# A change to a kernel

A Trainium2 kernel in raw Bass. Each change is traced through the code before it is run; then its result is given, and at the end why.

## The inputs

From the reference program:

~~~python
D_MODEL = 2048
BATCH = 1
SEQ = 256
DEPTH = 1
CHUNK = 64
N_MIXERS = 2
N_RWKV = (DEPTH + N_MIXERS - 1) // N_MIXERS
N_MAMBA = DEPTH // N_MIXERS
RWKV_HEAD = 64
RWKV_HEADS = D_MODEL // RWKV_HEAD
LORA_DECAY = 96
LORA_ICLR = 96
LORA_VALUE = 64
LORA_GATE = 256
GN_EPS = 64e-5
SSM_INNER = 2 * D_MODEL
SSM_HEAD = 64
SSM_HEADS = SSM_INNER // SSM_HEAD
SSM_GROUPS = 8
SSM_HPG = SSM_HEADS // SSM_GROUPS
SSM_STATE = 128
SSM_CONV = 4
SSM_BC = SSM_GROUPS * SSM_STATE
SSM_CONV_DIM = SSM_INNER + 2 * SSM_BC
SSM_PROJ = SSM_INNER + SSM_CONV_DIM + SSM_HEADS
FFN_HIDDEN = 5504
FFN_CONV = 3
RMS_EPS = 1e-6
N_MOD = 6
PLE_DIM = 256
ATTN_WIDTH = D_MODEL // 2
CONV_WIDTH = D_MODEL - ATTN_WIDTH
HEAD_DIM = 64
N_Q_HEADS = ATTN_WIDTH // HEAD_DIM
N_KV_HEADS = 4
GQA_GROUP = N_Q_HEADS // N_KV_HEADS
KV_WIDTH = N_KV_HEADS * HEAD_DIM
WINDOW = 128
BLOCK = 128
ROT_DIM = HEAD_DIM // 4
ROPE_THETA = 500000.0
CONV_K = 3
CONV_GROUPS = 16
EPS = 1e-6
NEG_INF = -1e30
def setup_inputs(seed=0):
    out = dict(first_inputs(seed))
    for name, value in second_inputs(seed + 1).items():
        if name != "x":
            out[name + "_2"] = value
    return out
def setup_inputs(seed=0):
    import zlib
    import numpy as np
    out = dict(_drawn_inputs(seed))
    spreads = {}
    factors = {'rwkv_w1': 4.282,
     'rwkv_w2': 4.278,
     'rwkv_a0': 3.441,
     'rwkv_ln_b': 8.0,
     'ffn_conv_b': 8.0,
     'norm_gain_2': 4.23,
     'q_norm_gain_2': 200.0,
     'k_norm_gain_2': 200.0,
     'attn_sinks_2': 64.0,
     'ple_gate_norm_gain_2': 198.5,
     'b_ple_gate_2': 200.0,
     'ple_norm_gain_2': 200.0,
     'w_ple_gate_2': 2.954}
    for name, (base, spread) in spreads.items():
        noise = np.random.default_rng([zlib.crc32(name.encode()), seed]).standard_normal(out[name].shape)
        drawn = base * np.exp(spread * noise) if base else spread * noise
        out[name] = jnp.asarray(drawn.astype(out[name].dtype))
    for name, factor in factors.items():
        out[name] = (out[name] * factor).astype(out[name].dtype)
    return out
~~~

## The kernel

This version passes the check below. Parts that the changes do not touch are left out, as marked.

~~~python
from math import exp
import numpy as np
import concourse.bass as bass
from concourse import mybir
from concourse.alu_op_type import AluOpType as ALU
ACT = mybir.ActivationFunctionType
F32 = mybir.dt.float32
F32R = mybir.dt.float32r
P = 128
T = 256
D = 2048
KT = D // P
HID = 5504
HT = HID // P
CH = 64
NC = T // CH
KB = 1024
OUT_ORDER = [0, 1, 2, 3, 4, 5, 6, 8, 9, 10, 11, 12, 13, 14, 7, 15]
PRM = {}
_n = 0
for _name, _w in (
    ("c", 16), ("nmpre", 16), ("nmpost", 16), ("nfpre", 16), ("nfpost", 16), ("mu", 96), ("a0", 16),
# ... lines 23 to 28 left out
NPRM = _n
CST = {}
# ... lines 31 to 37 left out
NCST = _n
# ... lines 39 to 44 left out
def constants():
    k = np.zeros((P, NCST), np.float32)
    i = np.arange(P)[:, None]
    j = np.arange(P)[None, :]
    put = lambda n, a: k.__setitem__((slice(None), slice(CST[n], CST[n] + a.shape[1])), a)
    put("idn", (i == j).astype(np.float32))
    put("one", np.ones((P, P), np.float32))
# ... lines 52 to 66 left out
def constants2():
# ... lines 68 to 85 left out
    t = np.arange(P)[None, :]
    own = np.where(q >= t, np.float32(0), np.float32(-1e30))
    prev = np.where(t > q, np.float32(0), np.float32(-1e30))
    k[:, CST2["m0"]:CST2["m0"] + P] = own
    k[:, CST2["m1"]:CST2["m1"] + T] = np.concatenate([prev, own], axis=1)
    return k
class Op:
    __slots__ = ("fn", "waits", "marked", "step", "sem", "val")
    def __init__(self, fn, waits, step):
        self.fn, self.waits, self.step, self.marked = fn, waits, step, False
        self.sem = self.val = None
class Queue:
    def __init__(self, nc, name):
        self.name, self.ops = name, []
        self.sems = [nc.alloc_semaphore(f"{name}_{i}") for i in range(4)]
    def add(self, fn, waits, step=1):
        flat = []
        stack = list(waits)
        while stack:
            w = stack.pop()
            if w is None:
                continue
            if isinstance(w, (list, tuple)):
                stack.extend(w)
            else:
                w.marked = True
                flat.append(w)
# ... lines 113 to 115 left out
    def aside(self, fn):
        self.ops.append(Op(fn, [], 0))
    def count(self):
        n = s = 0
        for op in self.ops:
            if op.sem is None and op.marked:
                n += 1
                if n > 16000:
                    n, s = 1, s + 1
                op.sem, op.val = self.sems[s], n
    def emit(self, eng):
        seen = {}
        for op in self.ops:
# ... lines 129 to 133 left out
            for n, (sem, val) in need.items():
                if seen.get(n, 0) < val:
                    eng.wait_ge(sem, val)
                    seen[n] = val
            if op.fn is None:
                continue
            i = op.fn(eng)
            if op.marked:
                i.then_inc(op.sem, op.step)
class Dma:
    def __init__(self, nc, name):
        self.sem, self.n = nc.alloc_semaphore(name), 0
    def start(self, q, out, in_, *waits):
        op = q.add(lambda e: e.dma_start(out, in_), waits, 16)
        self.n += 16
        op.sem, op.val, op.marked = self.sem, self.n, True
        return op
class Ring:
    def __init__(self, bufs):
        self.bufs, self.free, self.n = bufs, [[] for _ in bufs], 0
    def take(self):
        i = self.n % len(self.bufs)
        self.n += 1
        w = self.free[i]
        self.free[i] = []
        return self.bufs[i], w, self.free[i]
def interleave(*gens):
    live = list(gens)
    while live:
        for g in list(live):
            try:
                next(g)
            except StopIteration:
                live.remove(g)
def blend(slots, *parts):
    for _, i in sorted(((2 * s + 1) * slots // (2 * n), i) for i, (_, n) in enumerate(parts) for s in range(n)):
        next(parts[i][0])
    for g, _ in parts:
        assert next(g, parts) is parts
def drain(g):
    for _ in g:
        pass
def program(nc, d, out=None, stop=None, dbg=None):
    PE, V, S, G, SP = (Queue(nc, n) for n in ("pe", "dve", "act", "pool", "sp"))
    base = (nc.sbuf_base + 63) // 64 * 64
    top = nc.sbuf_usable_end
    def sb(name, shape, kb, dt=F32):
        off = base + int(kb * KB)
        size = 4 * int(np.prod(shape[1:]))
        assert off + size <= top, (name, off + size - top)
        return nc.alloc_sbuf_tensor_at(name, list(shape), dt, offset=off)
    bank = [nc.alloc_psum_tensor(f"bank{i}", [P, 512], F32) for i in range(8)]
    def mm(o, l, r, start, stop_, *w):
        return PE.add(lambda e: e.matmul(o, l, r, start=start, stop=stop_), w)
    def act(o, i, f, *w, bias=0.0, scale=1.0, accum=None):
        if accum is not None:
            return S.add(lambda e: e.activation(o, i, f, bias=bias, scale=scale, accum_out=accum), w)
        if f == ACT.Copy:
            return S.add(lambda e: e.activation(o, i, f, scale=scale), w)
        return S.add(lambda e: e.activation(o, i, f, bias=bias, scale=scale), w)
    def tt(q, o, a, b, op, *w):
        return q.add(lambda e: e.tensor_tensor(o, a, b, op), w)
    def stt(q, o, a, s, b, op0, op1, *w):
        return q.add(lambda e: e.scalar_tensor_tensor(o, a, s, b, op0, op1), w)
    def ts(q, o, a, s1, s2, op0, op1, *w):
        if op1 is None:
            return q.add(lambda e: e.tensor_scalar(o, a, s1, None, op0), w)
        return q.add(lambda e: e.tensor_scalar(o, a, s1, s2, op0, op1), w)
    def copy(q, o, a, *w):
        return q.add(lambda e: e.tensor_copy(o, a), w)
    def fill(q, o, val, *w):
        return q.add(lambda e: e.memset(o, val), w)
    spot = [0.0]
    def keep(name, shape, dt=F32):
        t = sb(name, shape, spot[0], dt)
        spot[0] += (4 * int(np.prod(shape[1:])) + 31) // 32 * 32 / KB
        return t
    prm, cst = keep("prm", [P, NPRM]), keep("cst", [P, NCST])
    mod, abt = keep("mod", [P, 96]), keep("abt", [P, 96])
    omka, gcol, sc16 = keep("omka", [P, 16]), keep("gcol", [P, 16]), keep("sc16", [P, 16])
    macc = sb("macc", [P, 512], spot[0])
    rs, sacc, lnt = keep("rs", [P, T]), keep("sacc", [P, T]), keep("lnt", [P, T])
    wk = [keep(f"wk{i}", [P, T]) for i in range(7)]
    NR, NH, NB = 8, 6, 4
    raw = [keep(f"raw{i}", [P, NB * P]) for i in range(NR)]
    whi = [keep(f"whi{i}", [P, NB * P], F32R) for i in range(NH)]
    wlo = [keep(f"wlo{i}", [P, NB * P], F32R) for i in range(NH)]
    R0 = spot[0]
    def pc(name, j=0, n=1):
        return prm[:, PRM[name] + j:PRM[name] + j + n]
    def cc(name, n=1, off=0):
        return cst[:, CST[name] + off:CST[name] + off + n]
    IDN, ONE, BON = cc("idn", P), cc("one", P), cc("bon", P)
    dprm, dcst = Dma(nc, "dprm"), Dma(nc, "dcst")
    tprm = dprm.start(SP, prm[:], d["prm"])
    tcst = dcst.start(SP, cst[:], d["cst"])
    class Stream:
        def __init__(self):
            self.items, self.ld, self.rel, self.at = [], [], [], 0
            self.hi, self.lo, self.nk, self.end, self.gen = [], [], [], [], []
            self.own, self.q, self.piece, self.delay = [], 0, NB, 0
            self.dma = [Dma(nc, f"dw{i}") for i in range(NR)]
        def plan(self, chunks, mods=()):
            b = [(d["ada"][s_, q, :, i * 512:(i + 1) * 512], (s_, q, i)) for s_, q in mods for i in range(KT)]
            self.items += [x for _, x in sorted([((i + 0.5) / len(chunks), x) for i, x in enumerate(chunks)] +
                                                [((i + 0.5) / len(b), x) for i, x in enumerate(b)], key=lambda y: y[0])]
        def load(self):
            n = len(self.ld)
            if n < min(self.at + NR, len(self.items)) and (n < NR or n - NR < len(self.own) and self.own[n - NR] not in later.live):
                src = self.items[n][0]
                self.ld.append(self.dma[n % NR].start(SP, raw[n % NR][:, :src.shape[1]], src, self.rel[n - NR] if n >= NR else None))
                return True
        def step(self):
            i = self.at
            while len(self.ld) <= i:
                if len(self.ld) >= NR:
                    later.finish(self.own[len(self.ld) - NR])
                self.load()
            while self.load():
                pass
            self.at += 1
            what = self.items[i][1]
            self.rel.append([])
            if isinstance(what, tuple):
                self.own.append(later.start(add_mod(raw[i % NR], self.ld[i], self.rel[i], *what)))
                return
            n = len(self.hi)
            self.nk.append(what)
            self.hi.append([])
            self.lo.append([])
            self.own.append(later.start(self.split(n, i)))
            self.gen.append(self.own[i])
        def split(self, n, i):
            used = self.end[n - NH] if n >= NH else None
            for _ in range(self.delay):
                yield
            for c in range(0, self.nk[n], self.piece):
                s_ = slice(c * P, min(c + self.piece, self.nk[n]) * P)
                r, h, l = raw[i % NR][:, s_], whi[n % NH][:, s_], wlo[n % NH][:, s_]
                th = act(h, r, ACT.Copy, self.ld[i], used)
                tl = tt(G if lo_on_pool(n) else V, l, r, h, ALU.subtract, th, used)
                self.hi[n].append(th)
                self.lo[n].append(tl)
                self.rel[i] += [th, tl]
                if s_.stop < self.nk[n] * P:
                    yield
        def block(self):
            i, q = len(self.end), self.q
            while len(self.hi) < i + NH and self.at < len(self.items):
                self.step()
            later.finish(self.gen[i])
            s_, p = slice(q * P, (q + 1) * P), q * len(self.hi[i]) // self.nk[i]
            return whi[i % NH][:, s_], wlo[i % NH][:, s_], self.hi[i][p], self.lo[i][p]
        def used(self, t):
            while self.load():
                pass
            self.q += 1
            if self.q == self.nk[len(self.end)]:
                self.q = 0
                self.end.append(t)
    def tiles(w, ns, kt):
        return [(w[n][:, k * P:min(k + NB, kt) * P], min(NB, kt - k)) for n in ns for k in range(0, kt, NB)]
    tmod, free, madd = {}, {i: None for i in range(8)}, {"bank": 7, "t": None, "free": None, "gen": None}
    def add_mod(b, td, rel, s_, q, i):
        for _ in range(W.delay):
            yield
        if i == 0:
            later.finish(madd["gen"])
        c = sc16[:, i:i + 1]
        if i == 0:
            t = ts(V, macc[:], b[:], c, None, ALU.mult, None, td, madd["free"])
        else:
            t = stt(V, macc[:], b[:], c, macc[:], ALU.mult, ALU.add, td, madd["t"])
        madd["t"] = t
        rel.append(t)
        if i == KT - 1:
            madd["gen"] = later.start(end_mod(s_, q))
    def end_mod(s_, q):
        t = madd["t"]
        for _ in range(4):
            yield
        n, c0 = madd["bank"], s_ * 16 + q * 4
        for i in range(4):
            m = mm(bank[n][:, i:i + 1], macc[:, i * P:(i + 1) * P], ONE[:, 0:1], True, True, t, free[n])
        madd["free"] = m
        tmod[s_, q] = free[n] = tt(V, mod[:, c0:c0 + 4], bank[n][:, 0:4], abt[:, c0:c0 + 4], ALU.add, m)
    class Later:
        def __init__(self):
            self.live = []
        def start(self, g):
            self.live.append(g)
            self.go([g])
            return g
        def finish(self, g):
            while g is not None and g in self.live:
                self.go([g])
        def go(self, gens):
            for g in list(gens):
                if next(g, self) is self:
                    self.live.remove(g)
        def tick(self):
            self.go(self.live)
        def flush(self):
            while self.live:
                self.tick()
    later = Later()
    share = [2]
    def lo_on_pool(i):
        return i % share[0] == 0
    W = Stream()
    def gemm(ps, free, ks, x2, x1, tx, done, step=2):
        for n, k in enumerate(ks):
            hi, lo, th, tl = W.block()
            w = [th, tx[k], free if n == 0 else None]
            if x2 is None:
                for i in range(2):
                    mm(ps[:, 0:T], hi, x1(k, i), n + i == 0, False, w if i == 0 else None)
                t = mm(ps[:, 0:T], lo, x1(k, 0), False, n == len(ks) - 1, tl)
            else:
                mm(ps[:, 0:512], hi, x2(k), n == 0, False, w)
                t = mm(ps[:, 0:T], lo, x1(k), False, n == len(ks) - 1, tl)
            W.used(t)
            if n % step == step - 1:
                yield
        done.append(t)
    def add_halves(o, ps, t, *w):
        a = act(o, ps[:, 0:T], ACT.Copy, t, *w)
        return tt(V, o, ps[:, T:512], o, ALU.add, a)
    def split_act(o_hi, o_lo, src, t, *w):
        h = act(o_hi, src, ACT.Copy, t, *w)
        l = tt(V, o_lo, src, o_hi, ALU.subtract, h)
        return [h, l]
    class Squares:
        def __init__(self, ring, free, sum_=sacc):
            self.ring, self.t, self.free, self.sum, self.tail = ring, None, free, sum_, None
        def add(self, src, *w, last=False):
            b, fr, end = self.ring.take()
            s = act(b, src, ACT.Square, *w, *fr)
            if last:
                self.tail = b, s
            elif self.t is None:
                self.t = copy(G, self.sum[:], b, s, self.free)
                end.append(self.t)
            else:
                self.t = tt(G, self.sum[:], self.sum[:], b, ALU.add, s, self.t)
                end.append(self.t)
            return s
        def rstd(self, o, ps, *w):
            m = mm(ps, ONE, self.sum[:], True, self.tail is None, self.t, tcst, *w)
            if self.tail is not None:
                m = mm(ps, ONE, self.tail[0], False, True, self.tail[1])
            return m, rsqrt(o, ps, 1.0 / D, "eps6", m)
    rsq = [None]
    def rsqrt(o, src, scale, eps, t, *w):
        a = act(lnt[:], src, ACT.Ln, t, rsq[0], bias=cc(eps), scale=scale)
        rsq[0] = act(o, lnt[:], ACT.Exp, a, *w, scale=-0.5)
        return rsq[0]
    def finish():
        dump = []
        if dbg:
            last = [q.last for q in (PE, V, S, G, SP)]
            for n, ap, _ in dbg:
                dd = Dma(nc, f"dbg_{n}")
                dump.append(dd.start(G if ap.dtype == F32R else SP, out[n], ap, *last))
            SP.add(None, dump)
        for q in (PE, V, S, G, SP):
            q.count()
        with nc.Block() as block:
            block.tensor(PE.emit)
            block.vector(V.emit)
            block.scalar(S.emit)
            block.gpsimd(G.emit)
            block.sync(SP.emit)
# ... lines 407 to 431 left out
    tabt = tt(V, abt[:], pc("ada_b", 0, 96), pc("ada_t", 0, 96), ALU.add, tprm)
    tom = ts(V, omka[:], pc("k_a", 0, 16), -1.0, 1.0, ALU.mult, ALU.add, tprm)
    gring = Ring([bank[0], bank[1]])
    adcol = [None]
    def load_lora(q):
        lw, lfr, lend = lwr.take()
        lora_w[q] = lw, dlw[q % 2].start(SP, lw[:], d["lora1"][:, q * 1792:(q + 1) * 1792], *lfr), lend
    def modulate(q):
        done = None
        for s in (1, 0):
            ps, fr, end = gring.take()
            for p in range(4):
                buf, bfr, bend = adr.take()
                td = dad[(adr.n - 1) % 4].start(SP, buf[:], d["ada"][s, q, :, p * 2048:(p + 1) * 2048], *bfr)
                for g in range(4):
                    m = mm(ps[32 * g:32 * g + 32, :], cs[:, 4 * p + g, :], buf[:, g, :], p == 0, p == 3, td, tcs, fr)
                bend.append(m)
                if done and p == 1:
                    modulated(*done)
                    done = None
                if s == 1 and p == 3 and q < 3:
                    load_lora(q)
                if p < 3:
# ... lines 455 to 460 left out
        modulated(*done)
        tg_[q] = stt(V, gcol[:, 4 * q:4 * q + 4], mod[:, 16 + 4 * q:20 + 4 * q], 1.0, pc("nmpre", 4 * q, 4),
                     ALU.add, ALU.mult, tmod[1, q])
        yield
    def modulated(s, q, ev, te, eend):
        for i in range(4):
            m = mm(bank[2][:, i:i + 1], ev[:, i * P:(i + 1) * P], ONE[:, 0:1], True, True, te, tcst, adcol[0])
        eend.append(m)
        c0 = s * 16 + q * 4
        tmod[s, q] = adcol[0] = tt(V, mod[:, c0:c0 + 4], bank[2][:, 0:4], abt[:, c0:c0 + 4], ALU.add, m, tabt)
    lora_w, tg_ = {}, {}
    wkr = Ring([w[:] for w in wk])
# ... lines 473 to 479 left out
    def vector_mix(o, xx, hj, n, j, q, *w):
        return stt(q, o, xx, pc("mu", 16 * n + j), hj, ALU.mult, ALU.add, *w)
    PW, PA_, PG = bank[4][0:96, 0:T], bank[5][0:96, 0:T], (bank[6][:, 0:T], bank[7][:, 0:T])
    th_h, txx, txA, lth_t = [], [], [], {}
    def shifted(j):
        hj, xx = h[:, j, 1:T + 1], xn[:, j, :]
        t = act(hj, xx, ACT.Identity, tn[j], tg_[j // 4], tmod[0, j // 4], bias=mod[:, j:j + 1], scale=gcol[:, j:j + 1])
        th_h.append(t)
        txx.append(tt(G, xx, h[:, j, 0:T], hj, ALU.subtract, t, z1))
        yield
        b, fr, end = wkr.take()
        c = vector_mix(b, xx, hj, 2, j, V, txx[j], *fr)
        yield
        txA.append(split_act(xmA[:, j, 0:T], xmA[:, j, T:512], b, c))
        end.append(txA[-1])
# ... lines 495 to 501 left out
            if late:
                lora_mm(*lora_w[q][0:2], *late)
            late = j, mx, b, mend
            yield
        lora_w[q][2].append(lora_mm(*lora_w[q][0:2], *late))
        yield
    def lora_mm(lw, tl, j, mx, b, mend):
        st, sp, jj = j == 0, j == KT - 1, j % 4
        mm(PW, lw[:, jj, 0:96], mx[:, 0, :], st, sp, tl, b[0])
        mm(PA_, lw[:, jj, 96:192], mx[:, 1, :], st, sp, b[1])
        mm(PG[0], lw[:, jj, 192:320], mx[:, 2, :], st, sp, b[2])
        lth_t["m"] = m = mm(PG[1], lw[:, jj, 320:448], mx[:, 2, :], st, sp)
        mend.append(m)
        return m
    for q in range(3):
        blend(9, (modulate(q + 1), 9), (lora(q), 5))
    W.plan(tiles(d["wv"], range(KT), KT), [(2, 0), (2, 1)])
    LAG, GO, RA = 4, 4, 4
    W.plan(tiles(d["wr"], range(RA), KT))
    chunks = []
    for i in range(KT + LAG):
        if i < KT:
            chunks += tiles(d["wk"], [i], KT)
        if i < KT - RA:
            chunks += tiles(d["wr"], [i + RA], KT)
        else:
            for n in range(2 * (i - KT + RA), 2 * (i - KT + RA) + 2):
                chunks += tiles(d["wo"][0], [n], GO) + tiles(d["wo"][1], [n], GO)
        if i >= KT:
            chunks += tiles(d["wo"][2], range(4 * (i - KT), 4 * (i - KT) + 4), GO)
    W.plan(chunks, [(2, 2), (2, 3)] + [(s_, q) for s_ in (4, 3) for q in range(4)])
    W.plan(tiles(d["wo"][3], range(KT), GO))
    madd["free"], madd["bank"] = [tn, msq], 3
    def gemm_tile(j, ks, x2, x1, tx, evac, step=2, tick=2):
        ps, fr, end = gring.take()
        done = []
        for i, _ in enumerate(gemm(ps, fr, ks, x2, x1, tx, done, step)):
            if i % tick == tick - 1:
                later.tick()
            yield
        later.start(evac(j, ps, done[0], end))
    def gemm_first(kt, x2, x1, tx, evac):
        ring = [gring.take() for _ in range(NB)]
        for k in range(kt):
            for n in range(NB):
                ps, fr, end = ring[n]
                hi, lo, th, tl = W.block()
                mm(ps[:, 0:512], hi, x2(k), k == 0, False, th, tx[k], fr if k == 0 else None)
                t = mm(ps[:, 0:T], lo, x1(k), False, k == kt - 1, tl)
                W.used(t)
                if k == kt - 1:
                    later.start(evac(n, ps, t, end))
            if k < kt - 1:
                later.tick()
            yield
    def gemm_phase(ns, kt, x2, x1, tx, evac, step=2):
        for j in ns:
            yield from gemm_tile(j, range(kt), x2, x1, tx, evac, step)
    tv, tr_ = [], []
    def evac_v(j, ps, t, end):
        tv.append(add_halves(vr[:, 0, j, :], ps, t, p1_end))
        end.append(tv[-1])
        yield
    def evac_r(j, ps, t, end):
        tr_.append(add_halves(vr[:, 1, j, :], ps, t, p1_end, tL, ta_))
        end.append(tr_[-1])
        yield
# ... lines 569 to 582 left out
    for g in late:
        next(g)
    for _ in range(3):
        W.step()
# ... lines 587 to 589 left out
    def hidden():
        yield from lora(3, False)
        p1_end.append(now())
        m = lth_t["m"]
        lth_t["w"] = act(lth[0:96, :], PW, ACT.Tanh, m)
        lth_t["a"] = act(lta[0:96, :], PA_, ACT.Copy, m)
        lth_t["g"] = [act(ltg[:, i, :], PG[i], ACT.Sigmoid, m) for i in range(2)]
        free.update({2: [adcol[0]], 3: [trs], 4: [lth_t["w"]], 5: [lth_t["a"]], 6: [lth_t["g"][0]], 7: [lth_t["g"][1]]})
        yield
        for c in range(4):
            yield from decays(c)
            yield from rates(c)
            if c > 0:
                spill(c - 1)
        yield
        spill(3)
        yield
    lasc = nc.dram_tensor("lasc", (KT, P, 2, T), F32).ap()
    dsp = [Dma(nc, f"dsp{i}") for i in range(2)]
    spilled = []
    def spill(c):
        s_ = slice(4 * c, 4 * c + 4)
        for i, (x, tx) in enumerate(((Lc, tL), (av, ta_))):
            spilled.append(dsp[i].start(SP, lasc[s_, :, i, :].rearrange("k p t -> p k t"), x[:, s_, :], tx))
    def decays(c):
        if True:
# ... lines 616 to 632 left out
    def rates(c):
        for j in range(4 * c, 4 * c + 4):
            n = 4 + j % 2
            m = mm(bank[n][:, 0:T], a2t[0:96, j * P:(j + 1) * P], lta[0:96, :], True, True, tda2, lth_t["a"], free[n])
            free[n] = act(av[:, j, :], bank[n][:, 0:T], ACT.Sigmoid, m, p1_end, bias=pc("a0", j))
            ta_.append(free[n])
            yield
    def mixes(n, xm, tx, *free):
        back, mixed = [], []
        for s_ in range(KT + 2):
            if s_ < KT:
                txx, fr, end = wkr.take()
                back.append((txx, tt(G, txx, h[:, s_, 0:T], h[:, s_, 1:T + 1], ALU.subtract, th_h[s_], z1, *fr), end))
            if 0 < s_ <= KT:
                txx, a, end = back[s_ - 1]
                txv, vfr, vend = wkr.take()
                mixed.append((txv, vector_mix(txv, txx, h[:, s_ - 1, 1:T + 1], n, s_ - 1, V, a, th_h[s_ - 1], *vfr), vend))
                end.append(mixed[-1][1])
            if s_ > 1:
                txv, c, vend = mixed[s_ - 2]
                tx.append(split_act(xm[:, s_ - 2, 0:T], xm[:, s_ - 2, T:512], txv, c, *free))
                vend.append(tx[-1])
            yield
    def phase(ns, x2, x1, tx, evac):
        for j in ns:
            yield from gemm_tile(j, range(KT), x2, x1, tx, evac)
    txB2, txA2 = [], []
    blend(128, (phase(range(KT), xa2, xa1, txA, evac_v), 128), (hidden(), 40), (mixes(0, xmB, txB2, p1_end), KT + 2))
    ttg = lth_t["g"]
    v_end = PE.last
    share[0] = 4
    blend(32, (phase(range(RA), xb2, xb1, txB2, evac_r), 32), (mixes(1, xmA, txA2, v_end), KT + 2))
    if dbg is not None:
        dbg[:] = [("vr", vr[:], 0), ("Lc", Lc[:], 0), ("av", av[:], 0), ("xk", xmA[:], 0)]
    if stop == "p2":
        return finish()
    W.piece, W.delay = 2, 2
    spot[0] = R0 + 64
    bkr = Ring([keep(f"bk{i}", [P, NC, 2 * CH]) for i in range(2)])
    arr = Ring([keep(f"ar{i}", [P, NC, 2 * CH]) for i in range(3)])
    atr = Ring([keep(f"at{i}", [P, NC, 2, 2 * CH]) for i in range(2)])
    bnr = Ring([keep(f"bn{i}", [P, NC, 2, CH]) for i in range(2)])
    svr = Ring([keep(f"sv{i}", [P, NC, 2 * CH]) for i in range(2)])
    uur = Ring([keep(f"uu{i}", [P, NC, CH]) for i in range(2)])
    ut, nt, pp = keep("ut", [P, NC, CH]), keep("nt", [P, NC, CH]), keep("pp", [P, NC, CH])
    st = [keep(f"st{i}", [P, CH]) for i in range(2)]
    std = keep("std", [P, CH])
    rh = keep("rh", [P, CH])
    assert spot[0] <= R0 + 96
    spot[0] = R0 + 128
    mlr = Ring([keep(f"ml{i}", [P, 2, 2, CH]) for i in range(4)])
    lar = Ring([keep(f"la{i}", [P, 2, T]) for i in range(2)])
    dpr = Ring([keep(f"dp{i}", [P, NC, CH + 1]) for i in range(3)])
    ysr = Ring([keep(f"ys{i}", [P, T]) for i in range(2)])
    kjr = Ring([keep(f"kj{i}", [P, T]) for i in range(2)])
    g2r = Ring([keep(f"g2{i}", [P, 2, P]) for i in range(2)])
    tA = Ring([w[:] for w in wk[0:6]])
    tD = Ring([wk[6][:], keep("wk7", [P, T])[:]])
    assert spot[0] <= R0 + 146.75
    dla = [Dma(nc, f"dla{i}") for i in range(2)]
    dg2 = [Dma(nc, f"dg2{i}") for i in range(2)]
    ph = (slice(0, CH), slice(CH, P))
    r_end = [q.last for q in (PE, V, S, G)] + spilled
    for b in dpr.bufs:
        tini = fill(V, b[:, :, 0:1], 1.0, r_end)
    S.aside(lambda e: e.preload_act_table_set("natural_log_exp_and_others"))
    for i in range(1, 8):
        free[i] = [free[i], r_end]
    for f in gring.free:
        f.append(r_end)
    madd["bank"], share[0] = 2, 1
    four = lambda ap: ap.rearrange("p (a b) -> p a b", a=NC)
    two = lambda ap: ap.unsqueeze(1).to_broadcast([P, 2, ap.shape[1]])
    flat = lambda ap: ap.rearrange("p a b -> p (a b)")
    kbuf, labuf, pair = {}, {}, [dict() for _ in range(KT)]
    tyh = [None] * KT
    def evac_k(j, ps, t, end):
        b, fr, bend = kjr.take()
        a = add_halves(b[:], ps, t, r_end, *fr)
        end.append(a)
        kbuf[j] = b, a, bend
        yield
    def prepare(j):
        R = pair[j]
        (kj, tk, kend), (la, tla, laend) = kbuf[j], labuf[j]
        Lj, aj = la[:, 0, :], la[:, 1, :]
        bk, bkf, R["bk_end"] = bkr.take()
        ar, arf, R["ar_end"] = arr.take()
        dp, dpf, R["dp_end"] = dpr.take()
        R["bk"], R["ar"], R["dp"] = bk, ar, dp
        q, qf, qe = tA.take()
        tq = act(q, kj[:], ACT.Square, tk, *qf, scale=pc("k_k", j))
        tdec = act(dp[:, :, 1:CH + 1], four(Lj), ACT.Exp, tini, tla, *dpf)
        f, ff, fe = tA.take()
        tf = act(f, aj, ACT.Identity, tom, *ff, bias=omka[:, j:j + 1], scale=pc("k_a", j))
        tinv = act(Lj, Lj, ACT.Exp, tdec, scale=-1.0)
        yield
        m = mm(bank[2][:, 0:T], BON, q, True, True, tq, free[2])
        qe.append(m)
        rn, rf, re_ = tA.take()
        trn = free[2] = ts(V, rn, bank[2][:, 0:T], 1e-24, None, ALU.max, None, m, *rf)
        trd = tt(G, ar[:, :, CH:2 * CH], four(vr[:, 1, j, :]), dp[:, :, 1:CH + 1], ALU.mult, tdec, tr_[j], *arf)
        yield
# ... lines 736 to 741 left out
        kn, nf, ne = tA.take()
        tkn = stt(V, kn, kj[:], pc("k_k", j), rn, ALU.mult, ALU.mult, trn, *nf)
        re_.append(tkn)
        kend += [tkn, tke]
        tkb = [tt(G, bk[:, :, CH:2 * CH], four(ke), four(f), ALU.mult, tke, *bkf)]
        yield
        tad = stt(V, ar[:, :, 0:CH], four(kn), -1.0, dp[:, :, 0:CH], ALU.mult, ALU.mult, tkn, *arf)
        tkb.append(tt(V, bk[:, :, 0:CH], four(kn), four(aj), ALU.mult, tkn, tae, *bkf))
        kee.append(tkb)
# ... lines 751 to 754 left out
        q, qf, qe = tA.take()
        t = stt(V, four(q), ar[:, :, CH:2 * CH], pc("r_k", j), bk[:, :, CH:2 * CH], ALU.mult, ALU.mult, trd, tkb, *qf)
        R["ready"] = [trd, tad, tkb]
        yield
        m = mm(bank[2][:, 0:T], BON, q, True, True, t, free[2])
        qe.append(m)
        free[2] = R["bonus"] = tt(V, vr[:, 1, j, :], bank[2][:, 0:T], vr[:, 0, j, :], ALU.mult, m, trd)
        yield
    def tr(o, i, *w):
        k = i.shape[0]
        idn = IDN if k == P else cc("id2", CH)[ph[i.base_partition() // CH], :]
        return PE.add(lambda e: e.transpose(o, i, idn), w)
    def turn(g, uu, t):
        o, i = flat(ut[:, 2 * g:2 * g + 2, :]), flat(uu[:, 2 * g:2 * g + 2, :])
        return V.add(lambda e: e.transpose(o, i), [t, free.get(("ut", g))])
    def invert(j):
        R = pair[j]
# ... lines 772 to 789 left out
        def mask(g, l):
            b, fr, end = mlr.take()
            n_ = nt[:, 2 * g:2 * g + 2, :].unsqueeze(1).to_broadcast([P, 2, 2, CH])
            m_ = cc("lm", 2 * CH, l * CH).rearrange("p (a b) -> p a b", a=2).unsqueeze(2).to_broadcast([P, 2, 2, CH])
            t = tt(G, b[:], n_, m_, ALU.mult, tn[g], *fr)
            if l == 4:
                free["nt", g] = t
            for i in range(2):
                tM[g, l + i] = b[:, i, :, :], t, end
        def scores(g):
            cs_ = slice(2 * g, 2 * g + 2)
            for h in range(2):
                B = bank[3 + h]
# ... lines 803 to 805 left out
                pa = B[:, 0:T].rearrange("p (a b) -> p a b", a=2)
                ta = tt(V, at[:, cs_, h, :], pa, two(cc("atm", P)), ALU.mult, m, *atf)
                free[3 + h] = act(bn[:, cs_, h, :], B[:, T:384].rearrange("p (a b) -> p a b", a=2), ACT.Copy, ta, *bnf)
                R["prod"].append(free[3 + h])
                tn[g] = [tn[g], act(nt[ph[h], cs_, :], at[ph[0], cs_, h, 0:CH], ACT.Copy, ta, free.get(("nt", g)))]
            R["bk_end"].append(m)
        def blocks(g):
            mask(g, 0)
            b, t, end = tM[g, 0]
            tu[g] = tt(G, uu[:, 2 * g:2 * g + 2, :], b, two(cc("id2", CH)), ALU.add, t, *uuf)
            end.append(tu[g])
            mask(g, 2)
# ... lines 818 to 826 left out
        def first(g, l):
            b, t, end = tM[g, l]
            B = bank[5 + g]
            for c in range(2):
                for h in range(2):
                    m = mm(B[ph[h], c * CH:(c + 1) * CH], b[ph[h], c, :], ut[ph[h], 2 * g + c, :], True, True, t, tt_[g], free[5 + g])
            end.append(m)
            free["ut", g] = m
            if l == 3:
                mask(g, 4)
            tp[g] = free[5 + g] = act(pp[:, 2 * g:2 * g + 2, :], B[:, 0:P].rearrange("p (a b) -> p a b", a=2), ACT.Copy, m,
                                      free.get(("pp", g)))
        def second(g, l):
            B = bank[5 + g]
            for c in range(2):
                for h in range(2):
                    m = mm(B[ph[h], P + c * CH:P + (c + 1) * CH], pp[ph[h], 2 * g + c, :], uu[ph[h], 2 * g + c, :], True, True,
                           tp[g], tu[g], free[5 + g])
            free["pp", g] = m
            u = uu[:, 2 * g:2 * g + 2, :]
            tu[g] = free[5 + g] = tt(V, u, B[:, P:2 * P].rearrange("p (a b) -> p a b", a=2), u, ALU.add, m)
            if l < 5:
                tt_[g] = turn(g, uu, tu[g])
# ... lines 850 to 862 left out
    def recur(j):
        R = pair[j]
        at, bn, sv, uu, ar, dp = R["at"], R["bn"], R["sv"], R["uu"], R["ar"], R["dp"]
        B = bank[7]
# ... lines 867 to 869 left out
        def outputs(c):
            if c > 0:
                for h in range(2):
                    mm(B[ph[h], T + c * CH:T + (c + 1) * CH], st[c % 2][ph[h], :], ar[ph[h], c, CH:2 * CH], True, False, free[7])
            for h in range(2):
                m = mm(B[ph[h], T + c * CH:T + (c + 1) * CH], sv[:, c, h * CH:(h + 1) * CH], at[:, c, h, CH:2 * CH], c == 0,
                       True, free[7], tsa)
            return m
        my = tsd = None
        for c in range(NC):
# ... lines 880 to 894 left out
            if c < NC - 1:
# ... lines 896 to 898 left out
                if c == 0:
                    tst = ts(V, st[1][:], B[:, 192:256], dc, None, ALU.mult, None, m, free.get("st1"))
                else:
                    tst = stt(V, st[(c + 1) % 2][:], B[:, 192:256], dc, std[:], ALU.mult, ALU.add, m, tsd, my)
                free[7] = tst
                if c < NC - 2:
                    tsd = ts(V, std[:], st[(c + 1) % 2][:], dp[:, c + 1, CH:CH + 1], None, ALU.mult, None, tst)
                yield
        m = outputs(NC - 1)
        free["st1"] = m
        free[7] = R["yready"] = act(ys[:], B[:, T:512], ACT.Copy, m, *yf)
# ... lines 910 to 913 left out
    def finish_pair(j):
        R = pair[j]
# ... lines 916 to 918 left out
        m = mm(bank[2][:, 0:T], BON, ys, True, True, R["yready"], free[2])
        free[2] = t1 = stt(V, ys, bank[2][:, 0:T], -1.0 / CH, ys, ALU.mult, ALU.add, m)
        yield
        sq_, sf, se = tD.take()
# ... lines 923 to 929 left out
        yn, nf, ne = tD.take()
        t = stt(V, yn, ys, pc("ln_w", j), rg, ALU.mult, ALU.mult, trg, *nf)
        re_.append(t)
        R["ys_end"].append(t)
        t = stt(V, yn, yn, pc("ln_b", j), vr[:, 1, j, :], ALU.add, ALU.add, t, R["bonus"])
        yield
        for i in range(2):
            m = mm(bank[2][:, 0:T], gb[:, i, :], ltg[:, i, :], i == 0, i == 1, tg2, ttg, free[2])
        gend.append(m)
        free[2] = t = tt(V, yn, yn, bank[2][:, 0:T], ALU.mult, m, t)
# ... lines 940 to 950 left out
    def evac_o(n, ps, t, end):
        if tyo[n] is None:
            tyo[n] = act(yo[n], ps[:, 0:T], ACT.Copy, t)
        else:
            tyo[n] = tt(V, yo[n], ps[:, 0:T], yo[n], ALU.add, t, tyo[n])
        end.append(tyo[n])
        yield
        if wsum[0] is not None:
            wsum[0].add(yo[n], tyo[n], last=n == KT - 1)
    def project(gs, ns):
        for n in ns:
            yield from gemm_tile(n, [GO * g + k for g in gs for k in range(GO)], None, xo, tyh, evac_o, 2, 1)
    def products(i):
        if i < KT:
            yield from gemm_tile(i, range(KT), xk2, xk1, txA2, evac_k, 2, 1)
        if i < KT - RA:
            yield from gemm_tile(i + RA, range(KT), xb2, xb1, txB2, evac_r, 2, 1)
        else:
            yield from project((0, 1), range(2 * (i - KT + RA), 2 * (i - KT + RA) + 2))
        if i >= KT:
            yield from project((2,), range(4 * (i - KT), 4 * (i - KT) + 4))
    def fetch(j):
        b, fr, end = lar.take()
        labuf[j] = b, dla[j % 2].start(SP, b[:], lasc[j], r_end, *fr), end
    for i in range(KT + LAG):
        if i < KT:
            fetch(i)
        parts = []
        for lag, f, n in ((2, invert, 16), (3, recur, 12), (4, finish_pair, 6), (1, prepare, 7)):
            if 0 <= i - lag < KT:
                parts.append((f(i - lag), n))
        blend(16, *parts, (products(i), 16))
    later.flush()
    k_end = now()
    xr = sb("xr", [P, KT, T], R0 + 118)
    ssq = sb("ssq", [P, T], R0 + 147)
    tx_ = Dma(nc, "dxr").start(SP, xr[:], d["x"], k_end)
    wkr = Ring([w[:] for w in wk])
    sq = wsum[0] = Squares(wkr, k_end, ssq)
    drain(project((3,), range(KT)))
    later.flush()
    share[0], W.piece, W.delay = 2, NB, 0
    if dbg is not None:
        dbg[:] = [("y", yhl[:], 0)]
    if stop == "p3":
        return finish()
    if dbg is not None:
        dbg[:] = [("yov", yov[:], 0), ("mod", mod[:, 0:80], 0)]
    if stop == "p4":
        return finish()
    rsum = [None]
    def residual(src, tsrc, x, tx, g0, gname, sq_in, res):
        S.aside(lambda e: e.preload_act_table_set("natural_log_exp_and_others"))
        tg = tt(V, gcol[:], mod[:, g0:g0 + 16], pc(gname, 0, 16), ALU.mult, list(tmod.values()), now())
        _, trs = sq_in.rstd(rs[:], bank[2][:, 0:T], now())
        late = []
        for j in range(KT + 2):
            if j < KT:
                a = stt(V, src[j], src[j], gcol[:, j:j + 1], rs[:], ALU.mult, ALU.mult, trs, tsrc[j], tg)
                res.append(tt((G, G, V)[j % 3], x[:, j, :], x[:, j, :], src[j], ALU.add, a, tx))
            if 0 < j <= KT:
                b, fr, end = wkr.take()
                late.append((b, act(b, x[:, j - 1, :], ACT.Square, res[j - 1], *fr), end))
            if j > 1:
                b, t, end = late.pop(0)
                m = mm(bank[2][:, T:512], ONE, b, j == 2, j == KT + 1, t, trs)
                end.append(m)
            rsum[0] = [m, a] if j > 1 else None
            yield
    W.plan([(d["fin0"][k], NB) for k in range(KT)])
    W.plan(tiles(d["fin"], range(2 * HT - NB), KT))
    gring = Ring([bank[0], bank[1], bank[5], bank[6]])
    for f in gring.free:
# ... lines 1024 to 1028 left out
    th2 = []
    tg = stt(V, gcol[:], mod[:, 64:80], 1.0, pc("nfpre", 0, 16), ALU.add, ALU.mult, rsum)
    trs = rsqrt(rs[:], bank[2][:, T:512], 1.0 / D, "eps6", rsum)
    begin = gemm_first(KT, X2, X1, th2, lambda *a: evac_f(*a))
    late = []
    for j in range(KT + 2):
        if j < KT:
            b, fr, end = wkr.take()
            a = tt(V, b, xr[:, j, :], rs[:], ALU.mult, trs, tx1[j], *fr)
            late.append((b, ts(V, b, b, gcol[:, j:j + 1], mod[:, 48 + j:49 + j], ALU.mult, ALU.add, a, tg), end))
        if 0 < j <= KT:
            b, a, end = late.pop(0)
# ... lines 1041 to 1043 left out
        if 1 < j < KT + 1:
            next(begin)
    if dbg is not None:
        dbg[:] = [("x1", xr[:], 0), ("h2", h2[:], 0)]
    if stop == "p5":
        return finish()
    W.plan(tiles(d["fout"], range(KT), HT), [(5, q) for q in range(4)])
    hid = sb("hid", [P, HT, 512], R0, F32R)
    f_end = now()
# ... lines 1053 to 1058 left out
    def conv3(u, y, w, t):
        a = ts(V, y, u[:, 2:T + 2], w(2), None, ALU.mult, None, *t)
        a = stt(V, y, u[:, 1:T + 1], w(1), y, ALU.mult, ALU.add, a)
        return stt(V, y, u[:, 0:T], w(0), y, ALU.mult, ALU.add, a)
    def evac_f(i, ps, t, end):
        u, ufr, uend = upr.take()
# ... lines 1065 to 1067 left out
        y, yfr, yend = fwk.take()
        a = ts(V, y, u[:, 2:T + 2], pc("fcw", 3 * i + 2), pc("fcb", i), ALU.mult, ALU.add, r, *yfr)
        a = stt(V, y, u[:, 1:T + 1], pc("fcw", 3 * i + 1), y, ALU.mult, ALU.add, a)
        a = stt(V, y, u[:, 0:T], pc("fcw", 3 * i), y, ALU.mult, ALU.add, a)
        uend.append(a)
        yield
        if i % 2 == 0:
            gate[0] = (y, act(y, y, ACT.Silu, a), yend)
        else:
            g, tg, gend = gate[0]
            m = i // 2
# ... lines 1079 to 1083 left out
    drain(begin)
    drain(gemm_phase(range(NB, 2 * HT), KT, X2, X1, th2, evac_f))
    later.flush()
    if dbg is not None:
        dbg[:] = [("hid", hid[:], 0)]
    if stop == "p6":
        return finish()
    fo = sb("fo", [P, KT, T], R0 + 86)
    fsq = sb("fsq", [P, T], R0 + 147)
    g_end = now()
    wkr = Ring([w[:] for w in wk])
    sq3 = Squares(wkr, g_end, fsq)
    madd["free"], madd["bank"], free[2] = [madd["free"], g_end], 2, [free[2], g_end]
    c2 = sb("c2", [P, NCST2], R0 + 134)
    tc2 = Dma(nc, "dc2").start(SP, c2[:], d["cst2"], g_end)
# ... lines 1099 to 1102 left out
    twp = [dwp[i].start(SP, wple[i][:].rearrange("p a b c -> p (a b c)"), d["wple"][i], g_end) for i in range(4)]
    W.plan([(d["win0"][k], NB) for k in range(KT)])
    segments = [s_ + i for s_ in (4, 44, 12) for i in range(8)] + [s_ + i for i in range(8) for s_ in (28, 36, 20)]
    W.plan(tiles(d["win"], [i - NB for i in segments], KT))
    tfo = []
    def evac_fo(j, ps, t, end):
        tfo.append(add_halves(fo[:, j, :], ps, t, g_end))
        end.append(tfo[-1])
        yield
        sq3.add(fo[:, j, :], tfo[j], last=j == KT - 1)
    drain(gemm_phase(range(KT), HT, lambda k: hid[:, k, :], lambda k: hid[:, k, 0:T], thid, evac_fo))
    later.flush()
    z_end = now()
    for i in range(3, 8):
        free[i] = [free[i], z_end]
# ... lines 1118 to 1122 left out
    def embed(j):
        n = 3 + j % 2
        for i in range(2):
            m = mm(bank[n][:, 0:T], wple[j // 4][:, j % 4, i, :], pin[:, i, :], i == 0, i == 1, twp[j // 4], tpin, free[n])
        tev.append(act(ev[:, j, :], bank[n][:, 0:T], ACT.Copy, m, z_end))
        q, qfr, qend = esq.take()
        free[n] = act(q, bank[n][:, 0:T], ACT.Square, m, tev[j], z_end, *qfr)
        esum[0] = copy(G, sae[:], q, free[n], z_end) if j == 0 else tt(G, sae[:], sae[:], q, ALU.add, free[n], esum[0])
        qend.append(esum[0])
    xg = sb("xg", [P, KT, 512], R0, F32R)
# ... lines 1133 to 1136 left out
    for j in range(KT + 2):
        next(more)
        if 0 < j <= KT:
            h_ = act(xg[:, j - 1, 0:T], xr[:, j - 1, :], ACT.Copy, tx2[j - 1], z_end, scale=pc("ng2", j - 1))
            txg.append([h_, stt(V, xg[:, j - 1, T:512], xr[:, j - 1, :], pc("ng2", j - 1), xg[:, j - 1, 0:T], ALU.mult, ALU.subtract, h_)])
        if j < KT:
            embed(j)
        if j > 2:
            next(begin)
    drain(more)
    free[2] = trs2 = rsqrt(rs2t[:], bank[2][:, T:512], 1.0 / D, "eps6", rsum[0], z_end)
# ... lines 1148 to 1150 left out
    def embedded():
        for j in range(KT):
            yield
            ten.append(stt(V, ev[:, j, :], ev[:, j, :], pc("png", j), rse[:], ALU.mult, ALU.mult, trse, tev[j], esum[0]))
    if dbg is not None:
        if stop == "p7":
            drain(embedded())
        dbg[:] = [("x2", xr[:], 0), ("e", ev[:], 0)]
    if stop == "p7":
        return finish()
    cos, sin = c2[:, 0:T], c2[:, T:2 * T]
    perm = c2[:, CST2["perm"]:CST2["perm"] + P]
# ... lines 1163 to 1181 left out
    def scaled(ps, t, end, o=None):
        fr, zend = [b2_end], None
        if o is None:
            o, fr, zend = zR.take()
        a = act(o, ps[:, 0:T], ACT.Copy, t, b2_end, *fr)
        a = tt(V, o, ps[:, T:512], o, ALU.add, a)
        end.append(a)
        yield
        return o, tt(V, o, o, rs2t[:], ALU.mult, a, trs2), zend
    def normed(ps, t, end, gname, o, tok, i):
# ... lines 1192 to 1198 left out
        rq, f2, e2 = zR.take()
        if tok is tqh and i == 0:
            S.aside(lambda e: e.preload_act_table_set("natural_log_exp_and_others"))
        free[7] = a = rsqrt(rq, bank[7][:, 0:T], 1.0 / 64, "eps6", m, *f2)
        yield
        yield
        a = stt(V, z, z, pc(gname), rq, ALU.mult, ALU.mult, a, tz_)
        e2.append(a)
        yield
# ... lines 1208 to 1215 left out
    def gated(ps, t, end, o, tok, i):
        _, a, _ = yield from scaled(ps, t, end, o)
        yield
        tok[i] = act(o, o, ACT.Silu, a)
    def evac_z(i, ps, t, end):
        if i >= 12:
            i = segments[i - NB]
        if i < 2:
            return normed(ps, t, end, "kg", kh[:, i, :], tkh, i)
# ... lines 1225 to 1233 left out
    def values(ps, t, end, i):
        _, a, _ = yield from scaled(ps, t, end, vz[:, i, :])
        yield
        for b in range(2):
            m = tr(bank[7][:, b * P:(b + 1) * P], vz[:, i, b * P:(b + 1) * P], a, free[7])
        free[7] = act(vn[:, :, i * P:(i + 1) * P], bank[7][:, 0:T].rearrange("p (a b) -> p a b", a=2), ACT.Copy, m, b2_end)
        tvn.append(free[7])
    cur = {}
    def convolve(ps, t, end, _, i):
# ... lines 1243 to 1255 left out
        elif i >= 28:
            cur["c", i - 28] = z, a, zend
        else:
            j = i - 20
            yield
# ... lines 1261 to 1267 left out
    def attend(j):
        kt = j // 4
        E = []
        for hh in range(2):
            B = bank[2 + hh]
# ... lines 1273 to 1275 left out
            e, ef, eend = eR.take()
            free[2 + hh] = stt(V, e[:], B[:, 0:384], 0.125, amask, ALU.mult, ALU.add, m, tc2, b2_end, *ef)
            E.append([e, free[2 + hh], eend])
        yield
        for hh in range(2):
# ... lines 1281 to 1284 left out
            snk = pc("sink", 2 * j + hh)
            n = ts(V, sm[:, 2:4], sm[:, 0:2], snk, -1.0, ALU.max, ALU.mult, m1, m2)
            s_ = ts(V, sm[:, 4:6], sm[:, 2:4], snk, None, ALU.add, None, n)
            x1 = act(e[:, 0:P], e[:, 0:P], ACT.Exp, n, m1, bias=sm[:, 2:3], accum=sm[:, 6:7])
# ... lines 1289 to 1302 left out
        for hh in range(2):
            e, eend, p1, p2 = E[hh]
            B = bank[4 + hh]
# ... lines 1306 to 1312 left out
        O = bank[6]
# ... lines 1314 to 1326 left out
    def attention():
        for j in range(8):
            yield from attend(j)
# ... lines 1330 to 1333 left out
    gring.free = four_banks.free[0:2]
    free[5], free[6] = four_banks.free[2:4]
# ... lines 1336 to 1348 left out
    def evac_x(j, ps, t, end):
        b, fr, bend = wkr.take()
        a = act(b, ps[:, 0:T], ACT.Copy, t, i_end, *fr)
        r = tt(V, b, ps[:, T:512], b, ALU.add, a)
        end.append(r)
        yield
        a = tt(V, xr[:, j, :], xr[:, j, :], b, ALU.add, r, tx2)
        bend.append(a)
        tx3.append(a)
        h_ = act(xg2[:, j, 0:T], xr[:, j, :], ACT.Copy, a, i_end, scale=pc("pgg", j))
        txo.append([h_, stt(V, xg2[:, j, T:512], xr[:, j, :], pc("pgg", j), xg2[:, j, 0:T], ALU.mult, ALU.subtract, h_)])
        sq5.add(xr[:, j, :], a, last=j == KT - 1)
# ... lines 1361 to 1396 left out
def pack(inputs):
    I = {k: np.asarray(v) for k, v in inputs.items()}
# ... lines 1399 to 1405 left out
    def put(n, a):
        prm[:, PRM[n]:PRM[n] + a.shape[1]] = a
# ... lines 1408 to 1418 left out
    put("qg", np.tile(I["q_norm_gain_2"][0], 2)[:, None])
    put("kg", np.tile(I["k_norm_gain_2"][0], 2)[:, None])
    heads = np.array([[0, 4], [1, 5], [2, 6], [3, 7], [8, 12], [9, 13], [10, 14], [11, 15]]).reshape(-1)
    put("sink", np.tile(I["attn_sinks_2"][0][heads][None, :], (P, 1)))
# ... lines 1423 to 1453 left out
def kernel(**inputs):
    import concourse.bacc as _bacc
    from concourse.bass_utils import run_bass_kernel_spmd as _run
    nc = _bacc.Bacc("TRN2", target_bir_lowering=False, num_devices=1)
    arrays = {f"in_{k}": v for k, v in pack(inputs).items()}
    d = {k[3:]: nc.dram_tensor(k, v.shape, F32, kind="ExternalInput").ap() for k, v in arrays.items()}
    d["out"] = nc.dram_tensor("out", (P, KT, T), F32, kind="ExternalOutput").ap()
    program(nc, d)
    r = _run(nc, [arrays], core_ids=[0])
    o = np.asarray(r.results[0]["out"])
    return np.ascontiguousarray(o.transpose(2, 1, 0).reshape(1, T, D))
~~~

## The check

Each version is built for the chip and then run in the instruction-level simulator with its race detector on. The run must end, and the outputs must be finite and agree with the reference within bounds. A version can fail by a data race, a semaphore race, a deadlock, NaN or inf, wrong values, a read of memory that it has not written, or a refusal by the build. The simulator fills memory that was never written with NaN and refuses most reads of bytes that still belong to an earlier tile.

## Change 1, to the kernel above

~~~diff
--- before.py
+++ after.py
@@ -300,16 +300,20 @@
         if i == 0:
             later.finish(madd["gen"])
         c = sc16[:, i:i + 1]
-        if i == 0:
-            t = ts(V, macc[:], b[:], c, None, ALU.mult, None, td, madd["free"])
-        else:
-            t = stt(V, macc[:], b[:], c, macc[:], ALU.mult, ALU.add, td, madd["t"])
-        madd["t"] = t
-        rel.append(t)
+        for b0 in range(0, NB, W.piece):
+            cs_ = slice(b0 * P, (b0 + W.piece) * P)
+            if i == 0:
+                t = ts(V, macc[:, cs_], b[:, cs_], c, None, ALU.mult, None, td, madd["free"])
+            else:
+                t = stt(V, macc[:, cs_], b[:, cs_], c, macc[:, cs_], ALU.mult, ALU.add, td, madd["t", b0])
+            madd["t", b0] = t
+            rel.append(t)
+            if cs_.stop < NB * P:
+                yield
         if i == KT - 1:
             madd["gen"] = later.start(end_mod(s_, q))
     def end_mod(s_, q):
-        t = madd["t"]
+        t = [madd["t", b] for b in range(0, NB, W.piece)]
         for _ in range(4):
             yield
         n, c0 = madd["bank"], s_ * 16 + q * 4
@@ -329,7 +333,7 @@
                 self.go([g])
         def go(self, gens):
             for g in list(gens):
-                if next(g, self) is self:
+                if g in self.live and next(g, self) is self:
                     self.live.remove(g)
         def tick(self):
             self.go(self.live)
@@ -337,9 +341,10 @@
             while self.live:
                 self.tick()
     later = Later()
-    share = [2]
+    share = [(1, 2)]
     def lo_on_pool(i):
-        return i % share[0] == 0
+        a, b = share[0]
+        return i % b < a
     W = Stream()
     def gemm(ps, free, ks, x2, x1, tx, done, step=2):
         for n, k in enumerate(ks):
@@ -529,7 +534,8 @@
                 chunks += tiles(d["wo"][0], [n], GO) + tiles(d["wo"][1], [n], GO)
         if i >= KT:
             chunks += tiles(d["wo"][2], range(4 * (i - KT), 4 * (i - KT) + 4), GO)
-    W.plan(chunks, [(2, 2), (2, 3)] + [(s_, q) for s_ in (4, 3) for q in range(4)])
+    W.plan(chunks[:24])
+    W.plan(chunks[24:], [(2, 2), (2, 3)] + [(s_, q) for s_ in (4, 3) for q in range(4)])
     W.plan(tiles(d["wo"][3], range(KT), GO))
     madd["free"], madd["bank"] = [tn, msq], 3
     def gemm_tile(j, ks, x2, x1, tx, evac, step=2, tick=2):
@@ -660,7 +666,7 @@
     blend(128, (phase(range(KT), xa2, xa1, txA, evac_v), 128), (hidden(), 40), (mixes(0, xmB, txB2, p1_end), KT + 2))
     ttg = lth_t["g"]
     v_end = PE.last
-    share[0] = 4
+    share[0] = 1, 4
     blend(32, (phase(range(RA), xb2, xb1, txB2, evac_r), 32), (mixes(1, xmA, txA2, v_end), KT + 2))
     if dbg is not None:
         dbg[:] = [("vr", vr[:], 0), ("Lc", Lc[:], 0), ("av", av[:], 0), ("xk", xmA[:], 0)]
@@ -700,7 +706,7 @@
         free[i] = [free[i], r_end]
     for f in gring.free:
         f.append(r_end)
-    madd["bank"], share[0] = 2, 1
+    madd["bank"], share[0] = 2, (1, 1)
     four = lambda ap: ap.rearrange("p (a b) -> p a b", a=NC)
     two = lambda ap: ap.unsqueeze(1).to_broadcast([P, 2, ap.shape[1]])
     flat = lambda ap: ap.rearrange("p a b -> p (a b)")
@@ -989,7 +995,7 @@
     sq = wsum[0] = Squares(wkr, k_end, ssq)
     drain(project((3,), range(KT)))
     later.flush()
-    share[0], W.piece, W.delay = 2, NB, 0
+    share[0], W.piece, W.delay = (1, 2), NB, 0
     if dbg is not None:
         dbg[:] = [("y", yhl[:], 0)]
     if stop == "p3":
~~~

### Trace

1. The hunks, in order.
 - `add_mod`: the one 512-column operation on `macc` becomes a loop over pieces of `W.piece` blocks. Tokens move to `madd["t", b0]`, and there is a `yield` between pieces.
 - `end_mod`: collects the piece tokens into a list.
 - `Later.go`: tests `g in self.live` before advancing `g`.
 - `share`/`lo_on_pool`: the share becomes a pair (a, b), set at four places.
 - `W.plan`: the first 24 of `chunks` get no modulation items; the other 136 are mixed with ten groups of 16.

2. The share. (1,2) gives `i % 2 < 1`, the old `i % 2 == 0`. (1,4) gives the old `i % 4 == 0`. (1,1) is always true, as `i % 1 == 0` was. No engine changes for any `lo` split.

3. Piece widths. With `W.piece` 4 the loop runs once, b0 = 0, columns 0:512, and `cs_.stop < 512` is false, so there is no yield. With `W.piece` 2 it runs for b0 = 0 (0:256) and b0 = 2 (256:512), with one yield. The operands are FP32 SBUF slices on VectorE with a `[P,1]` scalar, legal as before.

4. Can a group straddle a change of `W.piece`, so that `madd["t", 2]` is missing? Groups (2,0) and (2,1) lie inside the `wv` plan. After it come 16 `wr` chunks and 24 bare chunks. At `W.piece, W.delay = 2, 2` the lookahead is at most NH = 6 chunks, so it stays inside the 24. Every later group starts at piece 2. The return to `NB` follows `project((3,), ...)` and `later.flush()`, when all those items are consumed. The key exists wherever it is read.

5. Re-entry in `go`. `add_mod` at i = 0 calls `later.finish(madd["gen"])` inside a tick, so the tick's copied list can hold a finished generator. `if g in self.live` skips it, where `self.live.remove(g)` would otherwise raise an error.

6. Order inside a group. If items i and i+1 start between the same two ticks, one tick emits i piece 0 then i+1 piece 0, and the next emits both piece 1 operations. Each waits on its own `madd["t", b0]`, so the sums within a group are chained correctly.

7. Order across a group boundary. Item 0 of a new group is safe only if item 15 of the old group has finished, since only then does `madd["gen"]` name the old group's `end_mod`. Formerly item 15 did all its work and started `end_mod` in one advance, before item 0 came up in the list. Now it yields after piece 0. Can items 15 and 0 start with no tick between them?

8. The positions. The chunks number 64 (`wk`) + 48 (`wr`) + 32 (`wo[0]`, `wo[1]`) + 16 (`wo[2]`) = 160, so 136 remain after the first 24. The modulation items number 160. In chunk units, item m sits at 0.85(m + 0.5) and chunk j at j + 0.5. Around boundary 16g the two items sit at 13.6g ∓ 0.425:
 - g = 1: 13.175 to 14.025 contains 13.5, so a chunk separates them.
 - g = 2, 3, 4: 27.5, 40.5 and 54.5 separate them.
 - g = 5: 67.575 to 68.425 contains neither 67.5 nor 68.5.
 So item 79, i = 15 of (4,2), and item 80, i = 0 of (4,3), stand next to each other.

9. Does anything advance item 79 between those two steps? `block` loops `while len(self.hi) < i + NH`, and modulation items do not lengthen `hi`. One call therefore steps 79, 80 and chunk 68 with no tick. The `later.finish(self.own[len(self.ld) - NR])` inside `step` reaches an item eight places back, not 79.

10. The ticks, with delay 2. `start` gives both items their first yield; tick 1 gives the second. This corrects any reading that the delay costs two full ticks: bodies begin on tick 2.
 - Tick 2: 79 emits `stt` on `macc[:, 0:256]` and yields. Then 80 calls `finish` on the end of group (4,1), long done, and emits `ts` over `macc[:, 0:256]`. It waits only for `td` and the old `madd["free"]`.
 - Tick 3: 79 emits piece 1 and starts `end_mod`, which captures 80's `madd["t", 0]` and 79's `madd["t", 2]`. Then 80 emits `ts` over `macc[:, 256:512]`.
 - `end_mod` has four yields, one used by `start`, so its matmuls come on tick 7.
 Both halves of the finished (4,2) sum are overwritten before the matmuls that should read them are issued.

11. Synchronisation of those writes. 80's piece 0 follows 79's `stt` on the same VectorE bytes with no token from that `stt`. The Trainium skill says the DRAIN between Vector operations is a start gap and does not make a same-engine read after write safe; it gives no guarantee for this overwrite either, so this pair is a suspicion.

12. Across engines the gap is clearer. `end_mod`'s matmuls read all of `macc` on TensorE, but their token for 256:512 is 79's, older than 80's `ts`. Items 81 and 82, at 69.275 and 70.125, follow one per chunk, with two ticks per chunk. 81 emits on ticks 4 and 5 by the corrected count (it starts after tick 2), 82 on ticks 5 and 6 or one later. All write `macc` before the matmuls join the TensorE queue, and none of their tokens is in `t`. The architecture page of the Trainium skill says engines run in parallel and meet only through semaphores.

13. Could another wait cover it? `free[2]` is a VectorE token, but the last bank 2 evacuation need not be later than the newest `macc` write. TensorE waits in `invert` and `recur` could cover it by chance; parts of `invert`, `recur`, `prepare` and `finish_pair` are left out, so this stays open. Writes emitted after `end_mod`'s closing `tt` are safe, since that `tt` waits for `m` and stands ahead of them on VectorE.

14. Values. If everything happens to be ordered, `mod` columns 72:76, the (4,2) entries, receive the first few products of (4,3) instead of the full (4,2) sum. They feed `gcol` through `mod[:, 64:80]`, scaling 512 of 2048 channels ahead of the feed-forward part. The result is finite and wrong.

15. Forecast. The fault is the (4,2)/(4,3) boundary: the new yield lets the next group overwrite `macc` before `end_mod` exists for the old one. The lost sum is certain. The unordered accesses of `macc` occur in the same place and are met during the run, before outputs are compared. A data race is the likelier first report, with wrong values the close alternative.

Verdict before the run: it fails with a data race (chance of passing: 4 in 100).

### Result

The version failed with a data race.

~~~text
RaceCondition: Single-core race (core 0)
WRITE(macc_56) without proper synchronization with prior op WRITE(macc_56) which is DVE instruction #881, but this WRITE is only synchronized with DVE instructions through #875.
Prior Instruction I-16955 : DVE TensorScalarPtr wait:S[dw3]>=576 out=[dt.float32@macc_56_set:[[512, 128], [1, 256]]] in=[dt.float32@raw3_70_set:[[512, 128], [1, 256]], dt.float32@sc16_55_set+15:[[16, 128], [1, 1]], dt.float32@macc_56_set:[[512, 128], [1, 256]]] op0=AluOpType.mult reverse0=False op1=AluOpType.add reverse1=False apply_transpose=False is_tensor_scalar_addr=False is_scalar_tensor_tensor=True is_tensor_tensor_scan=False negate_second_output=False  update:S[dve_0]++1
Current Instruction I-16957 : DVE TensorScalarPtr wait:S[dw4]>=576 out=[dt.float32@macc_56_set:[[512, 128], [1, 256]]] in=[dt.float32@raw4_71_set:[[512, 128], [1, 256]], dt.float32@sc16_55_set:[[16, 128], [1, 1]]] op0=AluOpType.mult reverse0=False op1=AluOpType.bypass reverse1=False apply_transpose=False is_tensor_scalar_addr=False is_scalar_tensor_tensor=False is_tensor_tensor_scan=False negate_second_output=False  update:S[dve_0]++1
~~~

## Trying a fix

Steps 7 to 10 found it. I-16955 reads `raw3` and `sc16_55_set+15`: item 79, piece 0. I-16957 reads `raw4` and column 0: item 80. DVE #881 is unwaited, covered only through #875. Item 80 must first finish its predecessor, then the `end_mod` which that starts.

~~~diff
--- before.py
+++ after.py
@@ -256,5 +256,6 @@
             self.rel.append([])
             if isinstance(what, tuple):
-                self.own.append(later.start(add_mod(raw[i % NR], self.ld[i], self.rel[i], *what)))
+                madd["last"] = later.start(add_mod(raw[i % NR], self.ld[i], self.rel[i], *what))
+                self.own.append(madd["last"])
                 return
             n = len(self.hi)
@@ -294,9 +295,11 @@
     def tiles(w, ns, kt):
         return [(w[n][:, k * P:min(k + NB, kt) * P], min(NB, kt - k)) for n in ns for k in range(0, kt, NB)]
-    tmod, free, madd = {}, {i: None for i in range(8)}, {"bank": 7, "t": None, "free": None, "gen": None}
+    tmod, free, madd = {}, {i: None for i in range(8)}, {"bank": 7, "last": None, "free": None, "gen": None}
     def add_mod(b, td, rel, s_, q, i):
+        before = madd["last"]
         for _ in range(W.delay):
             yield
         if i == 0:
+            later.finish(before)
             later.finish(madd["gen"])
         c = sc16[:, i:i + 1]
~~~

Item 80 now drains item 79 and its `end_mod`, so its writes wait for the new `madd["free"]`, whose matmul waits for both piece tokens. `before` is captured during `start`, so it names neither the running generator nor a later item. Item 78 stands a chunk and two ticks earlier and is done. The early matmuls on bank 2 repeat the old pattern. The left-out lines and a fault hidden behind this first report are the remaining risk. Chance of passing: 88 in 100.

The patched version passed the check.

The patched version passes, which confirms the boundary fault; it was not run on a chip. The patch cures it. At the (4,2)/(4,3) boundary it gives up the second piece's later tick and the four yields of `end_mod`. It finishes only the immediate predecessor: a plan with three modulation items side by side could still run item 15's second piece before item 14's, so chaining every item would be safer.

## Why change 1 failed

The rule: a group's first item may write `macc` only after the last item of the group before has finished and its `end_mod` has set `madd["free"]`. Before the change, that last item had no yield after its delay and started `end_mod` in one advance; equal counts also kept a chunk between items.

A chip would be harmed (not run): the matmuls wait for item 80's `ts` on `macc[:, 0:256]`, so that half of the (4,2) sum is lost.

The trace in hindsight. The forecast was right, and steps 7 to 10 decided it. Step 11 named the exact reported pair but held it as "a suspicion"; the message shows that the check counts it as a race.

Step 12 is false in "All write `macc` before the matmuls join the TensorE queue". Item 82 starts after tick 4, so it emits on ticks 6 and 7; on tick 7 `end_mod` stands earlier in `live`, so item 82's second half comes after the matmuls.

The matmul reads that step 12 takes as unordered and the lost sum of step 14 were not reported, as the run stopped first; `later.finish(before)`, followed by `later.finish(madd["gen"])`, removes both in the patched version. Step 13 left its covering waits open on left-out lines.

Step 4's "Every later group starts at piece 2" is false for the groups (5, 0) to (5, 3), which are planned with `fout` after the return to `NB`. They run in one piece and read only `madd["t", 0]`, so the step's conclusion about the keys stands.

To carry over. When a yield is put inside a step that formerly published its successor's handle in one advance, check whether the next group's first item can run between the pieces, and recompute the merged plan for adjacent items at every group boundary.
